# A change to a kernel

A Trainium2 kernel in raw Bass. Each change is traced through the code before it is run; then its result is given, and at the end why.

## The inputs

From the reference program:

~~~python
D_MODEL = 1024
BATCH = 1
SEQ = 1024
DEPTH = 2
DEC_BATCH = 8
DEC_SEQ = 1
PAST_LEN = 256
PAGE_SIZE = 128
N_A_LAYERS = DEPTH // 2
N_B_LAYERS = DEPTH - N_A_LAYERS
EXPAND = 2
D_INNER = EXPAND * D_MODEL
HEADDIM_A = 64
N_HEADS_A = D_INNER // HEADDIM_A
D_STATE = 128
N_GROUPS_A = 8
HEADS_PER_GROUP = N_HEADS_A // N_GROUPS_A
CONV_W = 4
CONV_DIM = D_INNER + 2 * N_GROUPS_A * D_STATE
IN_PROJ_A = D_INNER + CONV_DIM + N_HEADS_A
SSD_CHUNK = 128
DT_MIN = 0.001
DT_MAX = 0.1
HEAD_DIM_B = 64
N_HEADS_B = D_MODEL // (2 * HEAD_DIM_B)
QK_WIDTH_B = N_HEADS_B * 2 * HEAD_DIM_B
V_WIDTH_B = N_HEADS_B * 2 * HEAD_DIM_B
Q_BLOCK = 128
ROPE_THETA = 10000.0
D_FF = 4 * D_MODEL
DN_ALPHA = (2 * DEPTH) ** 0.25
DN_BETA = (8 * DEPTH) ** -0.25
LN_EPS = 1e-5
RMS_EPS = 1e-5
kernel_name = 'yoco_mamba2_diffattn_step'
~~~

The reference program's inputs, by name, type and shape:

~~~text
x_prompt: float32 [1, 1024, 1024]
x_sample: float32 [8, 1, 1024]
state_conv: float32 [1, 8, 3, 4096]
state_ssm: float32 [1, 8, 32, 64, 128]
cache_k: float32 [20, 128, 8, 2, 64]
cache_v: float32 [20, 128, 8, 128]
page_table: int32 [8, 2]
w_in_a: float32 [1, 1024, 6176]
conv_w_a: float32 [1, 4, 4096]
conv_b_a: float32 [1, 4096]
dt_bias_a: float32 [1, 32]
a_log_a: float32 [1, 32]
d_skip_a: float32 [1, 32]
norm_a: float32 [1, 2048]
w_out_a: float32 [1, 2048, 1024]
w_kv: float32 [1024, 2048]
w_q_b: float32 [1, 1024, 1024]
lambda_q1_b: float32 [1, 64]
lambda_k1_b: float32 [1, 64]
lambda_q2_b: float32 [1, 64]
lambda_k2_b: float32 [1, 64]
subln_b: float32 [1, 128]
w_o_b: float32 [1, 1024, 1024]
w_up: float32 [2, 1024, 4096]
w_down: float32 [2, 4096, 1024]
ln_g: float32 [2, 2, 1024]
ln_b: float32 [2, 2, 1024]
~~~

## The kernel

This version passes the check below. Parts that the changes do not touch are left out, as marked.

~~~python
import math
from contextlib import ExitStack
import numpy as np
import concourse.bass as bass
from concourse import mybir
F32 = mybir.dt.float32
F32R = mybir.dt.float32r
BF16 = mybir.dt.bfloat16
I32 = mybir.dt.int32
ALU = mybir.AluOpType
ACT = mybir.ActivationFunctionType
AX = mybir.AxisListType
P = 128
D = 1024
SEQ = 1024
NB = 8
T = SEQ + NB
NCH = 3
CW = T // NCH
KD = D // P
D_INNER = 2048
GN = 1024
HEADS_A = 32
GROUPS = 8
R = HEADS_A // GROUPS
CHUNK = 128
CHUNKS = SEQ // CHUNK
CONV_DIM = D_INNER + 2 * GN
# ... lines 29 to 31 left out
D_FF = 4096
PAST = 256
PAGES = PAST // P
PHYS = NB * PAGES * 5 // 4
ALPHA = 4.0 ** 0.25
# ... lines 37 to 39 left out
FFB = D_FF // 512
MIX_HEAD_JOBS, MIX_HEAD_UNITS = 6, 6
MIX_JOBS, MIX_UNITS = 4 + 8 + 2, 4 + 2 + 2
ATT_JOBS, ATT_UNITS = 3 + 8, 3 + 1
MLP_JOBS, MLP_UNITS = FFB * 12, FFB * 8
J_MIX, U_MIX = 1, 1
J_MLP0, U_MLP0 = J_MIX + GROUPS * MIX_JOBS, U_MIX + GROUPS * MIX_UNITS
J_ATT, U_ATT = J_MLP0 + MLP_JOBS, U_MLP0 + MLP_UNITS
J_MLP1, U_MLP1 = J_ATT + HEADS_B * ATT_JOBS, U_ATT + HEADS_B * ATT_UNITS
# ... lines 49 to 57 stand in the diff
        self.j, self.u = job0, unit0
        self.i, self.dj, self.du = i, jobs, units
    def job(self, n=1):
        j = self.i * self.dj + self.j
        self.j += n
        return j + 1, 3 * j
    def unit(self):
        u = self.u
        self.u += 1
        return u % 2, self.i * self.du + u + 1
def program(nc, a, o):
    with ExitStack() as ctx:
        def sb(name, shape, dt=F32, into=None):
            return (into or ctx).enter_context(nc.sbuf_tensor(name, shape, dt))
        def sem(name):
            return ctx.enter_context(nc.semaphore(name))
        xh = sb("xh", [P, KD, T], F32R)
        xl = sb("xl", [P, KD, T], F32R)
        acc = sb("acc", [P, KD, T])
# ... lines 77 to 81 left out
        wh, wl = [wh0, wh1], [wl0, wl1]
        ident = sb("ident", [P, P])
        ones = sb("ones", [P, 3, P])
# ... lines 85 to 90 stand in the diff
        xbc = sb("xbc", [P, 4, T], F32, m)
        zs = sb("zs", [P, 2, T], F32, m)
# ... lines 93 to 106 left out
        scv = sb("scv", [P, 4, 3, NB], F32, m)
        pall = sb("pall", [P, GROUPS, 24], F32, m)
        pg = sb("pg", [P, 24], F32, m)
        cnew = sb("cnew", [P, 4, 11], F32, m)
# ... lines 111 to 117 stand in the diff
        m.close()
        m = ctx.enter_context(ExitStack())
        dtx = sb("dtx", [HEADS_A, T + NB], F32, m)
        dtt = sb("dtt", [HEADS_A, T], F32, m)
        scanm = sb("scanm", [HEADS_A, T], F32, m)
# ... lines 123 to 128 stand in the diff
        ah = sb("ah", [P, 1, T], F32R, m)
        al = sb("al", [P, 1, T], F32R, m)
        ob = sb("ob", [P, T], F32, m)
# ... lines 132 to 139 left out
        pp = sb("pp", [P, 2048], F32, m)
# ... lines 141 to 149 left out
        subg = sb("subg", [P, 1], F32, m)
# ... lines 151 to 156 left out
        ssc = sb("ssc", [P, PAGES, 2, NB], F32, m)
        wsm = sb("wsm", [P, 3, NB], F32, m)
        m.close()
        m = ctx.enter_context(ExitStack())
# ... lines 161 to 170 stand in the diff
        csd = nc.dram_tensor("csd", [2, HEADS_A, T + NB], F32, kind="Internal").ap()
        kgat = nc.dram_tensor("kgat", [NB * PAGES, P, D], F32, kind="Internal").ap()
        vgat = nc.dram_tensor("vgat", [NB * PAGES, P, D], F32, kind="Internal").ap()
        raw_in = [sem("raw_in0"), sem("raw_in1")]
        w_split = sem("w_split")
        unit_begun = sem("unit_begun")
        chunk_full = sem("chunk_full")
        bank_free = [sem(f"bank_free{c}") for c in range(NCH)]
        names = """const_in attc_in x_in x_hi x_ready outs ptab_in gathered
            dt_raw dt_abs dt_exp dt_soft a_neg cs_hi cs_lo cs_stored tok_ps tok_cp end_ps cd_done dte_arg dte_exp tok_done
# ... lines 181 to 193 stand in the diff
        def _(sp):
            for u in range(2):
                sp.dma_start(wraw[:, u], a["wstream"][u]).then_inc(raw_in[u], 16)
            sp.dma_start(acc[:], a["xT"]).then_inc(s["x_in"], 16)
            for dst, name in ((ident, "ident"), (ones, "ones"), (lnp, "lnp"), (row127, "row127"),
                              (capm, "capm"), (pall, "par"), (a32, "a32"), (scanm, "scanm")):
                sp.dma_start(dst[:], a[name]).then_inc(s["const_in"], 16)
# ... lines 201 to 207 left out
            sp.wait_ge(s["outs"], 16 * N_OUTS)
        @block.gpsimd
        def _(pool):
            def split(slot, loaded, begun):
                pool.wait_ge(raw_in[slot], loaded)
                if begun is not None:
                    pool.wait_ge(unit_begun, begun)
                nc.gpsimd.tensor_tensor(wh[slot][:].rearrange("p k m -> p (k m)"), wraw[:, slot].rearrange("p k m -> p (k m)"),
                                        one[:].to_broadcast([P, 8 * P]), ALU.mult)
                pool.drain()
                nc.gpsimd.tensor_tensor(wl[slot][:], wraw[:, slot], wh[slot][:].bitcast(F32),
                                        ALU.subtract).then_inc(w_split, 1)
# ... lines 220 to 228 left out
        def _(pe):
# ... lines 230 to 241 left out
            def unit(at):
                slot, nth = at.unit()
                pe.wait_ge(w_split, nth)
                return slot
            def jobs(at, n, kt, rh, rlo):
                for j in range(n):
                    if (j * kt) % 8 == 0:
                        slot = unit(at)
                    credits, done = at.job()
                    for c in range(NCH):
                        chunk_of((slot, credits, done), c, j % (8 // kt), kt, rh, rlo)
            pe.wait_ge(s["x_ready"], KD)
# ... lines 254 to 258 left out
            for k, src in enumerate((cs, dtx)):
                for c in range(CHUNKS):
                    last = nc.tensor.transpose(aux[:, 0, (k * CHUNKS + c) * HEADS_A:(k * CHUNKS + c + 1) * HEADS_A],
                                               src[:, c * CHUNK:(c + 1) * CHUNK], ident[0:HEADS_A, 0:HEADS_A])
            last.then_inc(s["tok_ps"], 1)
# ... lines 264 to 279 stand in the diff
                    slot = unit(at)
                outs = []
                def out_jobs(first):
                    for j in (first, first + 1):
# ... lines 284 to 286 left out
                        credits, done = at.job()
# ... lines 288 to 293 left out
                for c in range(CHUNKS):
                    cols = slice(c * CHUNK, (c + 1) * CHUNK)
# ... lines 296 to 323 left out
                    mm(aux[:, 3, 256:512], bt[:], xe[:], start=True, stop=True).then_inc(s["ssd_b"], 1)
                    if c == S_STEP:
                        for t in range(2):
                            last = mm(aux[:, 4, t * 16:t * 16 + 16], selt[:, t], csg[:, SEQ:SEQ + 16], start=True, stop=True)
                        last.then_inc(s["bcs_full"], 1)
                    if S_STEP < c <= S_STEP + 4:
# ... lines 330 to 334 left out
                        for b in range(4):
                            col = SEQ + 4 * (k // 2) + b
                            last = mm(aux[:, 4, b * 128:(b + 1) * 128], xbc[:, 2 + k % 2, col:col + 1].to_broadcast([P, P]),
                                      ident[:], start=True, stop=True)
                        last.then_inc(s["bc_full"], 1)
            at = Place(J_MIX, U_MIX)
            project_group(at, 0, False)
            scan_group(at, 0, False)
            with pe.Fori(1, GROUPS) as n:
# ... lines 344 to 371 stand in the diff
                    down(at, 0, (hb + 2 * i) * 12 + 12)
                    up(at)
                    down(at, 1, (hb + 2 * i) * 12 + 24)
                at = Place(j0 + 4 + 24 * (FFB // 2 - 1), u0 + 4 + 16 * (FFB // 2 - 1))
# ... lines 376 to 381 left out
            def perm_of(nth):
                pe.wait_ge(s["raw_full"], nth)
                for c in range(NCH):
                    last = mm(aux[:, 2 + c, 0:CW], perm[:], raw[:, c * CW:(c + 1) * CW], start=True, stop=True)
                last.then_inc(s["perm_full"], 1)
            def project_head(at, n, new, fin):
# ... lines 388 to 396 left out
                if fin:
# ... lines 398 to 402 left out
                    last.then_inc(s["srow_full"], 1)
# ... lines 404 to 413 left out
                if fin:
                    pe.wait_ge(s["wsm_ready"], p + 1)
                    pe.wait_ge(s["pv_in"], 16 * p + 16)
                    for b in range(NB):
                        for g in range(PAGES):
                            last = mm(aux[:, 1, 32 + b:33 + b], past[:, b * PAGES + g], wsm[:, g, b:b + 1],
                                      start=(g == 0), stop=(g == PAGES - 1))
                    last.then_inc(s["so_full"], 1)
                if new:
# ... lines 423 to 431 stand in the diff
                        last = nc.tensor.transpose(aux[:, 3 + c // 4, (c % 4) * 128:(c % 4) * 128 + 128],
                                                   raw[:, c * 128:(c + 1) * 128], ident[:])
                    last.then_inc(s["vt_ps"], 1)
                if fin:
                    pe.wait_ge(s["a_lo"], p + 1)
                    jobs(at, 8, 1, ah, al)
            def attend(n):
                def scores(i):
                    rows = slice(i * 128, (i + 1) * 128)
                    width = (i + 1) * 128
                    for m_ in range(2):
# ... lines 443 to 455 left out
                        last.then_inc(s["s_full"], 1)
                def turn(i):
                    pe.wait_ge(s["w_ready"], 8 * n + i + 1)
                    for k in range(i + 1):
                        last = nc.tensor.transpose(jb[:, k // 4, (k % 4) * 128:(k % 4) * 128 + 128],
                                                   pp[:, k * 128:(k + 1) * 128], ident[:])
                    last.then_inc(s["wt_ps"], 1)
                def values(i):
                    pe.wait_ge(s["wt_ready"], 8 * n + i + 1)
                    for k in range(i + 1):
                        for p, (vv, ww) in enumerate(((vth, wth), (vtl, wth), (vth, wtl))):
                            last = mm(jb[:, 2, 0:128], vv[:, k], ww[:, k], start=(k == 0 and p == 0),
                                      stop=(k == i and p == 2))
                    last.then_inc(s["pv_full"], 1)
                pe.wait_ge(s["vt_ready"], n + 1)
                scores(0)
                for i in range(8):
                    if i < 7:
                        scores(i + 1)
                    if i:
                        values(i - 1)
# ... lines 477 to 483 stand in the diff
            attend(0)
            with pe.Fori(1, HEADS_B) as n:
                at = Place(J_ATT + 3 - ATT_JOBS, U_ATT + 3 - ATT_UNITS, n, ATT_JOBS, ATT_UNITS)
# ... lines 487 to 493 left out
        def _(act):
            af = nc.scalar.activation
            for b in range(NCH):
                act.sem_inc(bank_free[b], 1)
# ... lines 498 to 501 left out
            act.dma_start(o["conv_old"], a["conv_keep"]).then_inc(s["outs"], 16)
# ... lines 503 to 516 left out
            af(dtt[:], dtt[:], ACT.Ln, bias=1.0).then_inc(s["dt_exp"], 1)
            act.wait_ge(s["dt_soft"], 1)
            af(csh[:], cs[:], ACT.Copy).then_inc(s["cs_hi"], 1)
            act.wait_ge(s["tok_ps"], 1)
            af(tok[:, 0:2], aux[:, 0].rearrange("p (k c h) -> p k c h", k=2, c=CHUNKS), ACT.Copy).then_inc(s["tok_cp"], 1)
# ... lines 522 to 530 left out
            def take(c, done, dst, func, **kw):
                act.wait_ge(chunk_full, done + c + 1)
                af(dst, jb[:, c, 0:CW], func, **kw).then_inc(bank_free[c], 1)
            def norm_sums(p):
                for t in range(2):
                    act.wait_ge(s["yg_ready"], 2 * p + t + 1)
# ... lines 537 to 543 stand in the diff
                    af(yh[:, t], y[:, t], ACT.Copy).then_inc(s["y_hi"], 1)
            def project_group(at, n, fin):
                if fin:
                    norm_sums(n - 1)
                    act.wait_ge(s["ssd_b"], 8 * n)
                    act.wait_ge(s["s_out"], 32 * n)
# ... lines 550 to 552 left out
                for t in range(4):
                    _, done = at.job()
# ... lines 555 to 559 left out
                    if t == 0 and fin:
                        act.wait_ge(s["cnew_out"], 16 * n)
                    af(cnew[:, t], pre[:, t % 2, 4 + SEQ - 3:4 + T], ACT.Copy).then_inc(s["pre_full"], 1)
                    if t == 0 and fin:
# ... lines 564 to 570 stand in the diff
            def scan_group(at, n, out):
                if out:
                    at.job(8)
# ... lines 574 to 577 left out
                for c in range(CHUNKS):
# ... lines 579 to 581 left out
                    af(bt[:], aux[:, 2, 256:384], ACT.Copy).then_inc(s["bt_ready"], 1)
                    act.wait_ge(s["d_ready"], x + 1)
                    af(dm[:, 0], dm[:, 0], ACT.Exp).then_inc(s["e_ready"], 1)
                    for t, zc in Z_FILL.get(c, ()):
                        if zc == 0:
                            _, done = at.job()
# ... lines 588 to 597 left out
                    if c == S_STEP:
# ... lines 599 to 601 left out
                        af(dts[:], v[:, :, 8:16], ACT.Copy).then_inc(s["dec_ready"], 1)
                    if c == 7:
                        act.wait_ge(s["s_new"], n + 1)
                        for t in range(2):
                            act.dma_start(o["ssm_s"][:, bass.ds(2 * n + t, 1)].rearrange("p a b n -> p (a b) n"),
                                          pre[:, t, 4:4 + SEQ].rearrange("p (b n) -> p b n", b=NB)).then_inc(s["s_out"], 16)
                act.wait_ge(s["h_done"], 8 * n + 8)
                act.dma_start(o["ssm_p"][:, bass.ds(n, 1)].rearrange("p a q -> p (a q)"), hst[:]).then_inc(s["h_out"], 16)
# ... lines 610 to 612 left out
            with act.Fori(1, GROUPS) as n:
                at = Place(J_MIX + 6 - MIX_JOBS, 0, n, MIX_JOBS, 0)
                project_group(at, n, True)
                scan_group(at, n, True)
            norm_sums(GROUPS - 1)
# ... lines 618 to 654 stand in the diff
                    at.job(8)
                    act.wait_ge(s["relu_done"], hb + 2 * i + 1)
                    up(at, 0, hb + 2 * i + 2)
                    at.job(8)
                    act.wait_ge(s["relu_done"], hb + 2 * i + 2)
                up(Place(j0 + 4 + 24 * (FFB // 2 - 1), 0), 1, hb + FFB - 1)
            act.wait_ge(s["h_out"], 16 * GROUPS)
            act.wait_ge(s["s_out"], 32 * GROUPS)
            act.wait_ge(s["cnew_out"], 16 * GROUPS)
# ... lines 664 to 670 stand in the diff
            act.dma_start(lamv[:], a["lamv"].partition_broadcast(P)).then_inc(s["attc_in"], 16)
            act.wait_ge(s["gathered"], 16 * 2 * NB * PAGES)
            act.wait_ge(s["lam_sum"], 1)
            af(lam[:, 0:2], lam[:, 0:2], ACT.Exp).then_inc(s["lam_exp"], 1)
            def project_head(at, n, new, fin):
                p = n - 1
                if new:
                    _, done = at.job()
# ... lines 679 to 684 left out
                if new:
                    act.wait_ge(s["rope_done"], 2 * n + 1)
                    af(qh[:], rot[:], ACT.Copy).then_inc(s["qk_hi"], 1)
# ... lines 688 to 691 left out
                if new:
                    _, done = at.job()
# ... lines 694 to 697 left out
                    af(kh[:], rot[:], ACT.Copy).then_inc(s["qk_hi"], 1)
                    act.dma_start(o["kT"][:, bass.ds(n, 1)].rearrange("p a t -> p (a t)"), rot[:]).then_inc(s["k_out"], 16)
                if fin:
                    act.wait_ge(s["o_smp"], p + 1)
                    af(pp[:, 0:T], ob[:], ACT.Square).then_inc(s["osq_done"], 1)
                if new:
                    _, done = at.job()
# ... lines 705 to 711 stand in the diff
                    act.drain().then_inc(s["raw_v"], 1)
                    act.wait_ge(s["raw_v"], n + 1)
                    act.dma_start(o["vT"][:, bass.ds(n, 1)].rearrange("p a t -> p (a t)"), raw[:]).then_inc(s["v_out"], 16)
                    act.wait_ge(s["vt_ps"], n + 1)
                    af(vth[:], aux[:, 3:5].rearrange("p a (b c) -> p (a b) c", b=4), ACT.Copy).then_inc(s["vt_hi"], 1)
                if fin:
                    act.wait_ge(s["on_ready"], p + 1)
                    af(ah[:, 0], ob[:], ACT.Copy).then_inc(s["a_hi"], 1)
                    at.job(8)
            def attend(n):
                act.dma_start(past[:], kgat[:, :, bass.ds(n * P, P)].rearrange("g t d -> t g d")).then_inc(s["pk_in"], 16)
                def output(i):
                    act.wait_ge(s["pv_full"], 8 * n + i + 1)
                    af(ob[:, i * 128:(i + 1) * 128], jb[:, 2, 0:128], ACT.Copy).then_inc(s["o_ready"], 1)
# ... lines 726 to 760 left out
        def _(dve):
            tt, ts, stt = nc.vector.tensor_tensor, nc.vector.tensor_scalar, nc.vector.scalar_tensor_tensor
            drain = dve.drain
            def f(ap):
                return ap.bitcast(F32)
# ... lines 766 to 787 left out
            tt(csl[:], cs[:], f(csh[:]), ALU.subtract).then_inc(s["cs_lo"], 1)
# ... lines 789 to 794 left out
            def add_job(at, k):
                _, done = at.job()
                for c in range(NCH):
                    cols = slice(c * CW, (c + 1) * CW)
                    dve.wait_ge(chunk_full, done + c + 1)
                    tt(acc[:, k, cols], jb[:, c, 0:CW], acc[:, k, cols], ALU.add).then_inc(bank_free[c], 1)
            def accumulate(at):
# ... lines 802 to 807 stand in the diff
                w = lambda k: pg[:, 4 * t + k:4 * t + k + 1]
                ts(ct[:], src[:, 4:4 + T], w(3), pg[:, 16 + t:17 + t], ALU.mult, ALU.add)
# ... lines 810 to 818 left out
            def gate(p):
                for t in range(2):
                    tt(y[:, t], y[:, t], zs[:, t], ALU.mult)
                    drain().then_inc(s["yg_ready"], 1)
# ... lines 823 to 834 stand in the diff
                    dve.wait_ge(s["y_hi"], 2 * p + t + 1)
                    tt(yl[:, t], y[:, t], f(yh[:, t]), ALU.subtract).then_inc(s["y_lo"], 1)
            def project_group(n, fin):
                if fin:
                    gate(n - 1)
                nc.vector.tensor_copy(pg[:], pall[:, bass.ds(n, 1)].rearrange("p a k -> p (a k)"))
                drain()
                dve.wait_ge(s["scv_in"], 16 * n + 16)
# ... lines 843 to 851 stand in the diff
            two = lambda ap: ap.rearrange("p (t l) -> p t l", t=2)
            b4 = lambda ap: ap.unsqueeze(2).to_broadcast([P, 4, P])
# ... lines 854 to 926 left out
            with dve.Fori(1, GROUPS) as n:
                at = Place(J_MIX + 6 + 4 - MIX_JOBS, 0, n, MIX_JOBS, 0)
# ... lines 929 to 984 stand in the diff
                    down(at)
                    up(at, 0, hb + 2 * i + 2)
                    down(at)
# ... lines 988 to 994 stand in the diff
            dve.wait_ge(s["attc_in"], 16 * N_ATTC)
            tt(lamv[:, 0:2], lamv[:, 0:2], lamv[:, 2:4], ALU.mult)
            drain()
            nc.vector.tensor_reduce(lam[:, 0:2], lamv[:, 0:2], AX.X, ALU.add)
# ... lines 999 to 1007 left out
            cv = lambda ap: ap.rearrange("p (c w) -> p c w", c=NCH)
# ... lines 1009 to 1022 left out
            def project_head(at, n, new, fin):
# ... lines 1024 to 1063 left out
                if fin:
                    dve.wait_ge(s["o_ready"], 8 * p + 8)
                    if new:
                        rope(n, 1)
# ... lines 1068 to 1082 stand in the diff
                    tt(vtl[:], aux[:, 3:5].rearrange("p a (b c) -> p (a b) c", b=4), f(vth[:]), ALU.subtract)
                    drain().then_inc(s["vt_ready"], 1)
                if fin:
# ... lines 1086 to 1092 stand in the diff
                    tt(wtl[:, 0:i + 1], jb[:, 0:2].rearrange("p a (b c) -> p (a b) c", b=4)[:, 0:i + 1],
                       f(wth[:, 0:i + 1]), ALU.subtract)
                    drain().then_inc(s["wt_ready"], 1)
                for i in range(8):
                    width = (i + 1) * 128
                    for m_ in range(2):
                        e = 16 * n + 2 * i + m_
                        dve.wait_ge(s["s_full"], e + 1)
                        src = aux[:, 2 * m_:2 * m_ + 2].rearrange("p a b -> p (a b)")[:, 0:width]
                        nc.vector.tensor_reduce(st[:, 6 + m_:7 + m_], src, AX.X, ALU.max)
                        drain()
                        ts(st[:, m_:m_ + 1], st[:, 6 + m_:7 + m_], -SCALE, None, ALU.mult).then_inc(s["nmax_ready"], 1)
# ... lines 1105 to 1132 left out
    at = [0]
# ... lines 1134 to 1152 left out
        up = _tiles(w_up[layer])
# ... lines 1154 to 1176 left out
        order = [[2 * g, 2 * g + 1, 16 + g, 24 + g] for g in range(GROUPS)]
# ... lines 1178 to 1188 left out
    a32 = np.zeros((HEADS_A, 4), np.float32)
# ... lines 1190 to 1192 left out
    lnp = np.stack([f("ln_g").reshape(4, D), f("ln_b").reshape(4, D)], 1)
# ... lines 1194 to 1201 left out
    ones = np.zeros((P, 3, P), np.float32)
# ... lines 1203 to 1218 left out
    inv = (np.float32(10000.0) ** (-np.arange(half, dtype=np.float32) / half)).astype(np.float32)
# ... lines 1220 to 1257 left out
    new = np.zeros((CONV_DIM // P, P, 11), np.float32)
# ... lines 1259 to 1261 left out
    new = new.reshape(CONV_DIM, 11)
# ... lines 1263 to 1271 left out
~~~

## The check

Each version is built for the chip and then run in the instruction-level simulator with its race detector on. The run must end, and the outputs must be finite and agree with the reference within bounds. A version can fail by a data race, a semaphore race, a deadlock, NaN or inf, wrong values, a read of memory that it has not written, or a refusal by the build. The simulator fills memory that was never written with NaN and refuses most reads of bytes that still belong to an earlier tile. The race detector takes semaphore waits and drains, with what follows from them, as order. Queue order serves between TensorE's matmuls and transposes, except in the row-tile case below; on another engine it does not order a compute instruction's write after an earlier compute instruction's read, whatever the distance. It also counts as data races, when nothing orders them, two engines on one PSUM bank and 32-partition quadrant, reads included; two matmuls from different row tiles of one tiling mode into one bank and quadrant; and two Pool instructions in which different Q7 cores both read or both write the same 16 partitions, the cores being counted from each operand's start partition. A wait on an engine's compute instruction covers its earlier compute instructions. Most reads of SBUF or PSUM bytes last written under another tensor's name are refused, padding included.

## Change 1, to the kernel above

~~~diff
--- before.py
+++ after.py
@@ -49,9 +49,11 @@
 UNITS = U_MLP1 + MLP_UNITS
 Z_FILL = {3: ((0, 0),), 4: ((0, 1), (0, 2)), 5: ((1, 0),), 6: ((1, 1),), 7: ((1, 2),)}
 S_STEP = 2
+UP_ORDER = [(j, c) for j in range(4) for c in range(NCH)]
+UP_ORDER_AFTER_NORM = [(j, c) for c in range(NCH) for j in range(2)] + UP_ORDER[6:]
 N_CONST = 9
 N_ATTC = 8
-N_OUTS = 1 + KD
+N_OUTS = 1 + NCH
 class Place:
     def __init__(self, job0, unit0, i=0, jobs=0, units=0):
         assert units % 2 == 0
@@ -85,6 +87,7 @@
         lnp = sb("lnp", [P, 4, 2, KD])
         eps = sb("eps", [P, 1])
         one = sb("one", [P, 1])
+        rstd = sb("rstd", [P, 2, 9])
         m = ctx.enter_context(ExitStack())
         yh = sb("yh", [P, 2, T], F32R, m)
         yl = sb("yl", [P, 2, T], F32R, m)
@@ -111,7 +114,6 @@
         dec = sb("dec", [P, 2, 8], F32, m)
         dts = sb("dts", [P, 2, 8], F32, m)
         xdt = sb("xdt", [P, 2, 8], F32, m)
-        a32 = sb("a32", [HEADS_A, 4], F32, m)
         ct = sb("ct", [P, T], F32, m)
         st2 = sb("st2", [P, 512], F32, m)
         gn = sb("gn", [P, 2], F32, m)
@@ -123,6 +125,7 @@
         cs = sb("cs", [HEADS_A, T + NB], F32, m)
         csh = sb("csh", [HEADS_A, T + NB], F32R, m)
         csl = sb("csl", [HEADS_A, T + NB], F32R, m)
+        a32 = sb("a32", [HEADS_A, 4], F32, m)
         row127 = sb("row127", [P, P], F32, m)
         m.close()
         m = ctx.enter_context(ExitStack())
@@ -161,10 +164,10 @@
         hh = [sb(f"hh{b}", [P, 4, T], F32R, m) for b in range(2)]
         hl = [sb(f"hl{b}", [P, 4, T], F32R, m) for b in range(2)]
         rl = sb("rl", [P, 4, CW], F32, m)
+        ln0 = sb("ln0", [P, T], F32, m)
         m.close()
         m = ctx.enter_context(ExitStack())
-        ln0 = sb("ln0", [P, T], F32, m)
-        lnq = sb("lnq", [P, 2, T], F32, m)
+        lnq = sb("lnq", [P, 2, KD, CW], F32, m)
         m.close()
         jb = ctx.enter_context(nc.psum_tensor("jb", [P, NCH, 512], F32))
         aux = ctx.enter_context(nc.psum_tensor("aux", [P, 5, 512], F32))
@@ -181,13 +184,13 @@
             sel_done par_half csg_in scv_in cnew_full cnew_out pre_full conv_done tanh_done xbc_done z_full z_done bc_full bc_used a_hi a_lo
             h_zero ssd_in ssd_off ssd_b bt_ready e2_ready d_ready e_ready m_ready h_done h_out
             s_in bcs_full dec_ready bb_full cb_full s_new s_out
-            yg_ready sq_done sq_sum rms_full rms_sqrt yn_ready y_hi y_lo
+            yg_ready sq_done sq_sum rms_full rms_sqrt rms_inv rms_scale yn_ready y_hi y_lo
             relu_done h_sq h_ready
-            ln_sum ln_mu ln_cent ln_sq ln_add ln_var ln_std ln_norm ln_aff ln_hi ln_lo
+            ln_sum ln_mu ln_cent ln_sq ln_add ln_var ln_std ln_inv ln_scale ln_norm ln_hi ln_lo
             lam_sum lam_exp lam_done raw_full perm_full rope_done qk_hi qk_lo k_out raw_v vt_ps vt_hi vt_ready v_out
             s_full nmax_ready p_ready w_ready wt_ps wt_hi wt_ready pv_full o_ready
             qb_full pk_in ssc_ready qkn_ready srow_full snm_ready sexp_ready sp_ready wsm_full wsm_ready pv_in so_full o_smp
-            osq_done orms_full orms_sqrt on_ready""".split()
+            osq_done orms_full orms_sqrt orms_inv orms_scale on_ready""".split()
         s = {n: sem(n) for n in names}
         block = ctx.enter_context(nc.Block())
         @block.sync
@@ -264,16 +267,27 @@
             pe.wait_ge(s["tok_cp"], 1)
             mm(aux[:, 1, 0:256], row127[:], tok[:, 0].rearrange("p c h -> p (c h)"), start=True,
                stop=True).then_inc(s["end_ps"], 1)
-            def rms(p, full, summed, src, k):
+            def rms_sums(p, full, summed, src, k):
                 pe.wait_ge(s[summed], p + 1)
-                for c in range(NCH):
-                    last = mm(aux[:, c, 0:CW], ones[:, k], src[:, c * CW:(c + 1) * CW], start=True, stop=True)
+                for b in range(9):
+                    t0 = min(b * P, T - P)
+                    last = mm(aux[:, 0, b:b + 1], src[:, t0:t0 + P], ones[:, k, 0:1], start=True, stop=True)
                 last.then_inc(s[full], 1)
+            def rms_spread(p, scale, inv):
+                pe.wait_ge(s[inv], p + 1)
+                for b in range(9):
+                    first = 0 if b < 8 else P - NB
+                    last = mm(aux[:, b // 4, (b % 4) * P:(b % 4) * P + P - first],
+                              rstd[:, 1, b:b + 1].to_broadcast([P, P]), ident[:, first:P], start=True, stop=True)
+                last.then_inc(s[scale], 1)
             def project_group(at, n, fin):
                 jobs(at, 1, KD, xh, xl)
                 if fin:
-                    rms(n - 1, "rms_full", "sq_sum", zs[:, 0], 1)
-                jobs(at, 3, KD, xh, xl)
+                    rms_sums(n - 1, "rms_full", "sq_sum", zs[:, 0], 1)
+                jobs(at, 1, KD, xh, xl)
+                if fin:
+                    rms_spread(n - 1, "rms_scale", "rms_inv")
+                jobs(at, 2, KD, xh, xl)
             def scan_group(at, n, out):
                 if out:
                     pe.wait_ge(s["y_lo"], 2 * n)
@@ -344,28 +358,61 @@
                 at = Place(J_MIX + 6 - MIX_JOBS, U_MIX + 6 - MIX_UNITS, n, MIX_JOBS, MIX_UNITS)
                 project_group(at, n, True)
                 scan_group(at, n, True)
-            rms(GROUPS - 1, "rms_full", "sq_sum", zs[:, 0], 1)
+            rms_sums(GROUPS - 1, "rms_full", "sq_sum", zs[:, 0], 1)
+            rms_spread(GROUPS - 1, "rms_scale", "rms_inv")
             pe.wait_ge(s["y_lo"], 2 * GROUPS)
             jobs(Place(J_MLP0 - 8, U_MLP0 - 2), 8, 2, yh, yl)
+            blocks = ((0, 0), (P, 0), (CW - P, 3 * P - CW))
             def layer_norm(l):
-                pe.wait_ge(s["ln_sum"], l + 1)
                 for c in range(NCH):
-                    last = mm(aux[:, c, 0:CW], ones[:, 0], ln0[:, c * CW:(c + 1) * CW], start=True, stop=True)
-                last.then_inc(s["ln_mu"], 1)
-                pe.wait_ge(s["ln_add"], 8 * l + 8)
+                    pe.wait_ge(s["ln_sum"], 3 * l + c + 1)
+                    mm(aux[:, c, 0:CW], ones[:, 0], ln0[:, c * CW:(c + 1) * CW], start=True, stop=True).then_inc(s["ln_mu"], 1)
+                def variance(c):
+                    pe.wait_ge(s["ln_add"], 3 * l + c + 1)
+                    for b, (t0, _) in enumerate(blocks):
+                        for k in range(4):
+                            last = mm(aux[:, c, 500 + b:501 + b], lnq[:, c % 2, k, t0:t0 + P], ones[:, 0, 0:1],
+                                      start=(k == 0), stop=(k == 3))
+                    last.then_inc(s["ln_var"], 1)
+                def spread(c):
+                    pe.wait_ge(s["ln_inv"], 3 * l + c + 1)
+                    for b, (t0, skip) in enumerate(blocks):
+                        last = mm(aux[:, c, t0 + skip:t0 + P], rstd[:, 1, 3 * c + b:3 * c + b + 1].to_broadcast([P, P]),
+                                  ident[:, skip:P], start=True, stop=True)
+                    last.then_inc(s["ln_scale"], 1)
+                variance(0)
+                spread(0)
+                variance(1)
+                spread(1)
+                variance(2)
+                spread(2)
+            def jobs_after_norm(at, l):
+                places = [(unit(at), *at.job()) for _ in range(2)]
                 for c in range(NCH):
-                    last = mm(aux[:, c, 0:CW], ones[:, 0], ln0[:, c * CW:(c + 1) * CW], start=True, stop=True)
-                last.then_inc(s["ln_var"], 1)
+                    pe.wait_ge(s["ln_lo"], 3 * l + c + 1)
+                    for j in range(2):
+                        slot, credits, _ = places[j]
+                        bank = (2 * c + j) % 3
+                        pe.wait_ge(bank_free[bank], places[0][1] + (2 * c + j) // 3)
+                        cols = slice(c * CW, (c + 1) * CW)
+                        for k in range(KD):
+                            for w, x, p in ((wh, xh, 0), (wh, xl, 1), (wl, xh, 2)):
+                                last = mm(jb[:, bank, 0:CW], w[slot][:, k], x[:, k, cols],
+                                          start=(k == 0 and p == 0), stop=(k == KD - 1 and p == 2))
+                                if k == 0 and p == 0 and (c, j) in ((0, 0), (2, 1)):
+                                    last.then_inc(unit_begun, 1)
+                        last.then_inc(chunk_full, 1)
             def mlp(layer):
                 j0, u0 = ((J_MLP0, U_MLP0), (J_MLP1, U_MLP1))[layer]
-                pe.wait_ge(s["ln_lo"], 8 * (2 * layer + 1))
                 hb = layer * FFB
                 def up(at):
                     jobs(at, 4, KD, xh, xl)
                 def down(at, b, nth):
                     pe.wait_ge(s["h_ready"], nth)
                     jobs(at, 8, 4, hh[b], hl[b])
-                up(Place(j0, u0))
+                at = Place(j0, u0)
+                jobs_after_norm(at, 2 * layer)
+                jobs(at, 2, KD, xh, xl)
                 with pe.Fori(0, FFB // 2 - 1) as i:
                     at = Place(j0 + 4, u0 + 4, i, 24, 16)
                     up(at)
@@ -423,9 +470,12 @@
                     vp = (unit(at), *at.job())
                     chunk_of(vp, 0, 0, KD, xh, xl)
                 if fin:
-                    rms(p, "orms_full", "osq_done", pp, 2)
+                    rms_sums(p, "orms_full", "osq_done", pp, 2)
                 if new:
                     chunk_of(vp, 1, 0, KD, xh, xl)
+                if fin:
+                    rms_spread(p, "orms_scale", "orms_inv")
+                if new:
                     chunk_of(vp, 2, 0, KD, xh, xl)
                     pe.wait_ge(s["raw_v"], n + 1)
                     for c in range(8):
@@ -477,7 +527,7 @@
                     turn(i)
                 values(7)
                 pe.wait_ge(s["o_ready"], 8 * n + 8)
-            pe.wait_ge(s["ln_lo"], 16)
+            pe.wait_ge(s["ln_lo"], 6)
             pe.wait_ge(s["attc_in"], 16 * N_ATTC)
             at = Place(J_ATT, U_ATT)
             project_head(at, 0, True, False)
@@ -537,7 +587,7 @@
                     af(zs[:, t], y[:, t], ACT.Square).then_inc(s["sq_done"], 1)
             def norm_root(p):
                 act.wait_ge(s["rms_full"], p + 1)
-                af(zs[:, 1].rearrange("p (c w) -> p c w", c=NCH), aux[:, 0:3, 0:CW], ACT.Sqrt, bias=eps[:]).then_inc(s["rms_sqrt"], 1)
+                af(rstd[:, 0], aux[:, 0, 0:9], ACT.Sqrt, bias=eps[:]).then_inc(s["rms_sqrt"], 1)
             def norm_hi(p):
                 for t in range(2):
                     act.wait_ge(s["yn_ready"], 2 * p + t + 1)
@@ -564,7 +614,7 @@
                         norm_root(n - 1)
                     act.wait_ge(s["conv_done"], 4 * n + t + 1)
                     af(pre[:, t % 2, 4:4 + T], ct[:], ACT.Tanh).then_inc(s["tanh_done"], 1)
-                    if t == 0 and fin:
+                    if t == 1 and fin:
                         norm_hi(n - 1)
                 act.wait_ge(s["pre_full"], 4 * n + 4)
                 act.dma_start(o["conv_new"][:, bass.ds(n, 1)].rearrange("p a t k -> p (a t) k"), cnew[:]).then_inc(s["cnew_out"], 16)
@@ -618,37 +668,47 @@
             norm_root(GROUPS - 1)
             norm_hi(GROUPS - 1)
             def layer_norm(l):
-                for k in range(KD):
-                    act.wait_ge(s["ln_cent"], 8 * l + k + 1)
-                    if k >= 2:
-                        act.wait_ge(s["ln_add"], 8 * l + k - 1)
-                    af(lnq[:, k % 2], acc[:, k], ACT.Square).then_inc(s["ln_sq"], 1)
-                act.wait_ge(s["ln_var"], l + 1)
-                af(lnq[:, 0].rearrange("p (c w) -> p c w", c=NCH), aux[:, 0:3, 0:CW], ACT.Sqrt, bias=eps[:]).then_inc(s["ln_std"], 1)
-                for k in range(KD):
-                    act.wait_ge(s["ln_norm"], 8 * l + k + 1)
-                    af(acc[:, k], acc[:, k], ACT.Identity, scale=lnp[:, l, 0, k:k + 1], bias=lnp[:, l, 1, k:k + 1]).then_inc(s["ln_aff"], 1)
-                    if l < 3:
-                        act.drain()
-                        af(xh[:, k], acc[:, k], ACT.Copy).then_inc(s["ln_hi"], 1)
-                    else:
-                        act.wait_ge(s["ln_aff"], 8 * l + k + 1)
-                        act.dma_start(o["yT"][:, k], acc[:, k]).then_inc(s["outs"], 16)
+                def squares(c, g):
+                    act.wait_ge(s["ln_cent"], 6 * l + 2 * c + g + 1)
+                    if c == 2:
+                        act.wait_ge(s["ln_var"], 3 * l + 1)
+                    af(lnq[:, c % 2, 4 * g:4 * g + 4], acc[:, 4 * g:4 * g + 4, c * CW:(c + 1) * CW], ACT.Square).then_inc(s["ln_sq"], 1)
+                def root(c):
+                    act.wait_ge(s["ln_var"], 3 * l + c + 1)
+                    af(rstd[:, 0, 3 * c:3 * c + 3], aux[:, c, 500:503], ACT.Sqrt, bias=eps[:]).then_inc(s["ln_std"], 1)
+                def shift(c):
+                    for k in range(KD):
+                        act.wait_ge(s["ln_norm"], 24 * l + 8 * c + k + 1)
+                        cols = slice(c * CW, (c + 1) * CW)
+                        dst = xh if l < 3 else acc
+                        af(dst[:, k, cols], acc[:, k, cols], ACT.Identity, bias=lnp[:, l, 1, k:k + 1]).then_inc(s["ln_hi"], 1)
+                    if l == 3:
+                        act.wait_ge(s["ln_hi"], 24 * l + 8 * c + 8)
+                        act.dma_start(o["yT"][:, :, c * CW:(c + 1) * CW], acc[:, :, c * CW:(c + 1) * CW]).then_inc(s["outs"], 16)
+                for c in (0, 1):
+                    for g in (0, 1):
+                        squares(c, g)
+                root(0)
+                root(1)
+                for g in (0, 1):
+                    squares(2, g)
+                root(2)
+                for c in range(NCH):
+                    shift(c)
             def mlp(layer):
                 j0 = (J_MLP0, J_MLP1)[layer]
                 hb = layer * FFB
-                def up(at, b, block_):
-                    for j in range(4):
-                        _, done = at.job()
-                        for c in range(NCH):
-                            e = block_ * 12 + j * 3 + c
-                            slot = (j * 3 + c) % 4
-                            if not isinstance(e, int) or e >= 4:
-                                act.wait_ge(s["h_ready"], e - 3)
-                            take(c, done, rl[:, slot], ACT.Relu)
-                            act.drain()
-                            af(hh[b][:, j, c * CW:(c + 1) * CW], rl[:, slot], ACT.Square).then_inc(s["h_sq"], 1)
-                up(Place(j0, 0), 0, hb)
+                def up(at, b, block_, order=UP_ORDER):
+                    _, done = at.job(4)
+                    for x, (j, c) in enumerate(order):
+                        e = block_ * 12 + x
+                        if not isinstance(e, int) or e >= 4:
+                            act.wait_ge(s["h_ready"], e - 3)
+                        act.wait_ge(chunk_full, done + x + 1)
+                        af(rl[:, x % 4], jb[:, x % 3, 0:CW], ACT.Relu).then_inc(bank_free[x % 3], 1)
+                        act.drain()
+                        af(hh[b][:, j, c * CW:(c + 1) * CW], rl[:, x % 4], ACT.Square).then_inc(s["h_sq"], 1)
+                up(Place(j0, 0), 0, hb, UP_ORDER_AFTER_NORM)
                 with act.Fori(0, FFB // 2 - 1) as i:
                     at = Place(j0 + 4, 0, i, 24, 0)
                     up(at, 1, hb + 2 * i + 1)
@@ -664,7 +724,7 @@
             layer_norm(0)
             mlp(0)
             layer_norm(1)
-            act.wait_ge(s["ln_lo"], 16)
+            act.wait_ge(s["ln_lo"], 6)
             for dst, name in ((cos, "cos"), (sin, "sin"), (perm, "perm"), (mbf, "mbf"), (subg, "subg"),
                               (half, "half"), (pair, "pair")):
                 act.dma_start(dst[:], a[name]).then_inc(s["attc_in"], 16)
@@ -705,7 +765,7 @@
                     take(0, done, raw[:, 0:CW], ACT.Copy)
                 if fin:
                     act.wait_ge(s["orms_full"], p + 1)
-                    af(pp[:, 0:T].rearrange("p (c w) -> p c w", c=NCH), aux[:, 0:3, 0:CW], ACT.Sqrt, bias=eps[:]).then_inc(s["orms_sqrt"], 1)
+                    af(rstd[:, 0], aux[:, 0, 0:9], ACT.Sqrt, bias=eps[:]).then_inc(s["orms_sqrt"], 1)
                 if new:
                     for c in (1, 2):
                         take(c, done, raw[:, c * CW:(c + 1) * CW], ACT.Copy)
@@ -802,6 +862,20 @@
                 for k in range(KD):
                     add_job(at, k)
                 drain()
+            def accumulate_last(at):
+                for k in range(KD):
+                    _, done = at.job()
+                    for c in range(NCH):
+                        cols = slice(c * CW, (c + 1) * CW)
+                        dve.wait_ge(chunk_full, done + c + 1)
+                        tt(acc[:, k, cols], jb[:, c, 0:CW], acc[:, k, cols], ALU.add).then_inc(bank_free[c], 1)
+                        drain()
+                        if k == 1:
+                            tt(ln0[:, cols], acc[:, 0, cols], acc[:, 1, cols], ALU.add)
+                        elif k > 1:
+                            last = tt(ln0[:, cols], ln0[:, cols], acc[:, k, cols], ALU.add)
+                            if k == KD - 1:
+                                last.then_inc(s["ln_sum"], 1)
             def conv(n, t):
                 dve.wait_ge(s["pre_full"], 4 * n + t + 1)
                 src = pre[:, t % 2]
@@ -823,12 +897,14 @@
                 dve.wait_ge(s["sq_done"], 2 * p + 2)
                 tt(zs[:, 0], zs[:, 0], zs[:, 1], ALU.add)
                 drain().then_inc(s["sq_sum"], 1)
+            def invert(p, root, inv):
+                dve.wait_ge(s[root], p + 1)
+                nc.vector.reciprocal(rstd[:, 1], rstd[:, 0])
+                drain().then_inc(s[inv], 1)
             def norm(p):
-                dve.wait_ge(s["rms_sqrt"], p + 1)
-                nc.vector.reciprocal(zs[:, 1], zs[:, 1])
-                drain()
+                dve.wait_ge(s["rms_scale"], p + 1)
                 for t in range(2):
-                    stt(y[:, t], y[:, t], gn[:, t:t + 1], zs[:, 1], ALU.mult, ALU.mult)
+                    stt(y[:, t], y[:, t], gn[:, t:t + 1], aux[:, 0:3].rearrange("p a b -> p (a b)")[:, 0:T], ALU.mult, ALU.mult)
                     drain().then_inc(s["yn_ready"], 1)
             def norm_lo(p):
                 for t in range(2):
@@ -843,9 +919,11 @@
                 for t in range(4):
                     conv(n, t)
                     if t == 0 and fin:
+                        invert(n - 1, "rms_sqrt", "rms_inv")
+                    if t == 1 and fin:
                         norm(n - 1)
                     silu(n, t)
-                    if t == 0 and fin:
+                    if t == 1 and fin:
                         norm_lo(n - 1)
             hd = lambda ap: ap.unsqueeze(2).to_broadcast([P, R, HD])
             v4 = lambda ap: ap.rearrange("p (r q) -> p r q", r=R)
@@ -929,56 +1007,74 @@
                 project_group(n, True)
                 scan_group(at, n, True)
             gate(GROUPS - 1)
+            invert(GROUPS - 1, "rms_sqrt", "rms_inv")
             norm(GROUPS - 1)
             norm_lo(GROUPS - 1)
-            accumulate(Place(J_MLP0 - 8, 0))
+            dve.wait_ge(s["h_out"], 16 * GROUPS)
+            dve.wait_ge(s["cnew_out"], 16 * GROUPS)
+            dve.wait_ge(s["s_out"], 32 * GROUPS)
+            accumulate_last(Place(J_MLP0 - 8, 0))
             def layer_norm(l):
-                tt(ln0[:], acc[:, 0], acc[:, 1], ALU.add)
-                for k in range(2, KD):
+                def centre(c):
+                    dve.wait_ge(s["ln_mu"], 3 * l + c + 1)
+                    for g in (0, 1):
+                        v = acc[:, 4 * g:4 * g + 4, c * CW:(c + 1) * CW]
+                        tt(v, v, aux[:, c, 0:CW].unsqueeze(1).to_broadcast([P, 4, CW]), ALU.subtract).then_inc(s["ln_cent"], 1)
+                def add_squares(c):
+                    dve.wait_ge(s["ln_sq"], 6 * l + 2 * c + 2)
+                    tt(lnq[:, c % 2, 0:4], lnq[:, c % 2, 0:4], lnq[:, c % 2, 4:8], ALU.add).then_inc(s["ln_add"], 1)
+                def invert_root(c):
+                    dve.wait_ge(s["ln_std"], 3 * l + c + 1)
+                    nc.vector.reciprocal(rstd[:, 1, 3 * c:3 * c + 3], rstd[:, 0, 3 * c:3 * c + 3]).then_inc(s["ln_inv"], 1)
+                def scale(c):
+                    dve.wait_ge(s["ln_scale"], 3 * l + c + 1)
+                    for k in range(KD):
+                        v = acc[:, k, c * CW:(c + 1) * CW]
+                        stt(v, v, lnp[:, l, 0, k:k + 1], aux[:, c, 0:CW], ALU.mult, ALU.mult).then_inc(s["ln_norm"], 1)
+                def low(c):
+                    if l < 3:
+                        for k in range(KD):
+                            cols = slice(c * CW, (c + 1) * CW)
+                            dve.wait_ge(s["ln_hi"], 24 * l + 8 * c + k + 1)
+                            last = stt(xl[:, k, cols], acc[:, k, cols], lnp[:, l, 1, k:k + 1], f(xh[:, k, cols]), ALU.add, ALU.subtract)
+                        last.then_inc(s["ln_lo"], 1)
+                drain()
+                centre(0)
+                centre(1)
+                add_squares(0)
+                centre(2)
+                invert_root(0)
+                add_squares(1)
+                drain()
+                scale(0)
+                invert_root(1)
+                add_squares(2)
+                low(0)
+                scale(1)
+                invert_root(2)
+                low(1)
+                scale(2)
+                low(2)
+                if l < 3:
                     drain()
-                    tt(ln0[:], ln0[:], acc[:, k], ALU.add)
-                drain().then_inc(s["ln_sum"], 1)
-                dve.wait_ge(s["ln_mu"], l + 1)
-                cv = lambda ap: ap.rearrange("p (c w) -> p c w", c=NCH)
-                for k in range(KD):
-                    tt(cv(acc[:, k]), cv(acc[:, k]), aux[:, 0:3, 0:CW], ALU.subtract).then_inc(s["ln_cent"], 1)
-                for k in range(KD):
-                    dve.wait_ge(s["ln_sq"], 8 * l + k + 1)
-                    if k == 0:
-                        nc.vector.tensor_copy(ln0[:], lnq[:, 0])
-                    else:
-                        tt(ln0[:], ln0[:], lnq[:, k % 2], ALU.add)
-                    drain().then_inc(s["ln_add"], 1)
-                dve.wait_ge(s["ln_std"], l + 1)
-                nc.vector.reciprocal(lnq[:, 1], lnq[:, 0])
-                drain()
-                for k in range(KD):
-                    tt(acc[:, k], acc[:, k], lnq[:, 1], ALU.mult).then_inc(s["ln_norm"], 1)
-                if l < 3:
                     for k in range(KD):
-                        dve.wait_ge(s["ln_hi"], 8 * l + k + 1)
-                        tt(xl[:, k], acc[:, k], f(xh[:, k]), ALU.subtract)
-                        drain().then_inc(s["ln_lo"], 1)
-                        ts(acc[:, k], acc[:, k], ALPHA, None, ALU.mult)
+                        ts(acc[:, k], acc[:, k], lnp[:, l, 1, k:k + 1], ALPHA, ALU.add, ALU.mult)
                     drain()
             def mlp(layer):
                 j0 = (J_MLP0, J_MLP1)[layer]
                 hb = layer * FFB
-                def up(at, b, block_):
+                def up(at, b, block_, order=UP_ORDER):
                     at.job(4)
-                    for j in range(4):
-                        for c in range(NCH):
-                            e = block_ * 12 + j * 3 + c
-                            slot = (j * 3 + c) % 4
-                            dve.wait_ge(s["h_sq"], e + 1)
-                            tt(rl[:, slot], rl[:, slot], rl[:, slot], ALU.mult)
-                            drain()
-                            tt(hl[b][:, j, c * CW:(c + 1) * CW], rl[:, slot], f(hh[b][:, j, c * CW:(c + 1) * CW]),
-                               ALU.subtract).then_inc(s["h_ready"], 1)
+                    for x, (j, c) in enumerate(order):
+                        cols = slice(c * CW, (c + 1) * CW)
+                        dve.wait_ge(s["h_sq"], block_ * 12 + x + 1)
+                        tt(rl[:, x % 4], rl[:, x % 4], rl[:, x % 4], ALU.mult)
+                        drain()
+                        tt(hl[b][:, j, cols], rl[:, x % 4], f(hh[b][:, j, cols]), ALU.subtract).then_inc(s["h_ready"], 1)
                 def down(at):
                     accumulate(at)
                     drain().then_inc(s["relu_done"], 1)
-                up(Place(j0, 0), 0, hb)
+                up(Place(j0, 0), 0, hb, UP_ORDER_AFTER_NORM)
                 with dve.Fori(0, FFB // 2 - 1) as i:
                     at = Place(j0 + 4, 0, i, 24, 0)
                     up(at, 1, hb + 2 * i + 1)
@@ -988,7 +1084,7 @@
                 at = Place(j0 + 4 + 24 * (FFB // 2 - 1), 0)
                 up(at, 1, hb + FFB - 1)
                 down(at)
-                down(at)
+                accumulate_last(at)
             layer_norm(0)
             mlp(0)
             layer_norm(1)
@@ -1068,15 +1164,14 @@
                     dve.wait_ge(s["so_full"], p + 1)
                     tt(ob[:, SEQ:T], aux[:, 1, 32:40], smp[:, 2], ALU.add)
                     drain().then_inc(s["o_smp"], 1)
+                    invert(p, "orms_sqrt", "orms_inv")
                 if new:
                     at.job(3)
                     dve.wait_ge(s["raw_v"], n + 1)
                     nc.vector.tensor_copy(smp[:, 2], raw[:, SEQ:T])
                 if fin:
-                    dve.wait_ge(s["orms_sqrt"], p + 1)
-                    nc.vector.reciprocal(pp[:, 0:T], pp[:, 0:T])
-                    drain()
-                    stt(ob[:], ob[:], subg[:, 0:1], pp[:, 0:T], ALU.mult, ALU.mult)
+                    dve.wait_ge(s["orms_scale"], p + 1)
+                    stt(ob[:], ob[:], subg[:, 0:1], aux[:, 0:3].rearrange("p a b -> p (a b)")[:, 0:T], ALU.mult, ALU.mult)
                     drain().then_inc(s["on_ready"], 1)
                 if new:
                     dve.wait_ge(s["vt_hi"], n + 1)
@@ -1086,7 +1181,10 @@
                     dve.wait_ge(s["a_hi"], p + 1)
                     tt(al[:, 0], ob[:], f(ah[:, 0]), ALU.subtract)
                     drain().then_inc(s["a_lo"], 1)
-                    accumulate(at)
+                    if new:
+                        accumulate(at)
+                    else:
+                        accumulate_last(at)
             def attend(n):
                 def low(i):
                     dve.wait_ge(s["wt_hi"], 8 * n + i + 1)
~~~

### Trace

1. Diff, in order.
 - Constants: `UP_ORDER`, `UP_ORDER_AFTER_NORM`, `N_OUTS` = 1 + 3.
 - Buffers: `rstd` new. `a32` moves to the dt overlay. `ln0` moves behind `rl`. `lnq` becomes [P,2,8,344].
 - Semaphores: `rms_inv`, `rms_scale`, `ln_inv`, `ln_scale`, `orms_inv` and `orms_scale` added; `ln_aff` removed.
 - PE: `rms` splits into `rms_sums` and `rms_spread`. `layer_norm` works per chunk in aux banks 0 to 2. `jobs_after_norm` replaces the first two up jobs and uses `w_split`, `unit_begun`, `bank_free` and `chunk_full`. Two rms calls in `project_head`. `ln_lo` 16 becomes 6.
 - ACT: small square roots, `norm_hi` at t = 1, a new `layer_norm`, and `up` with an order and banks `x % 3`.
 - DVE: `accumulate_last`, `invert`, `norm` reading PSUM, a new `layer_norm`, three DMA waits before the last mix accumulation.

2. Overlays. `lnq` takes 2·8·344·4 = 22016 bytes from the overlay start, against 3·4128 = 12384 before for `ln0` and `lnq`. It covers `yh`, `yl` and part of `xbc`, or `hh`. ACT first writes it after `ln_cent`, which follows `ln_mu`, which follows the earlier matmuls on PE. `ln0` starts at 66048 + 5504 = 71552, beyond `rl`. In the mix stage the added `h_out`, `cnew_out` and `s_out` waits cover the output DMAs. At the attention stage the matching offsets and the waits on `k_out` and `v_out` lie in left-out lines, so that place stays undecided.

3. `a32`, with 16 bytes per partition, sits before `row127` in the dt overlay. Could the shift put `row127` on `pall`, which is loaded at the start? The printed dt tensors total about 25 KB, while `pall` lies after `yh`, `yl`, `xbc` and `zs`, that is, past 41280. The shift is too small to matter on the printed sizes.

4. RMS. For b = 0..8, `t0` is 0, 128, ..., then min(1024, 904) = 904. The square root reads `aux[:, 0, 0:9]`, DVE inverts, and PE spreads: b = 5 goes to bank 1, columns 128:256; b = 8 has `first` = 120 and writes bank 2, columns 0:8, which are tokens 1024..1031. The flattened aux read `[0:T]` matches. Each of `rms_sqrt`, `rms_inv` and `rms_scale` rises once per p. PE overwrites the sums only after `rms_inv`, which follows ACT's read. Each DVE instruction has one PSUM tensor input, within the PSUM page's limit.

5. Norm per chunk. `ln_cent` gives 6 per norm, two per chunk; `squares(2, g)` waits for `6l + 5 + g` and for `ln_var` ≥ 3l + 1, so PE has finished with `lnq[:, 0]`. Blocks (0,0), (128,0), (216,40) cover 0..343. Bank c columns 500..502 do not meet 0..343. `spread(c)` writes bank c only after `ln_inv`, which follows the square root's read and DVE's `centre`. `ln_hi` is 24 per norm, `ln_lo` 3 for l = 0, 1, 2; the thresholds 6 and `3*l + c + 1` fit.

6. Banks after the norm. x = 2c + j runs 0..5 on banks 0,1,2,0,1,2, and the credit is `places[0][1] + x // 3`. ACT takes bank `x % 3` at `done + x + 1` and frees it. Jobs 2 and 3 continue at x = 6. These counts agree.

7. Weight slots. `U_MLP0` = 1 + 8·8 = 65. The preceding out jobs use units 63 and 64. In `jobs_after_norm`, `places = [(unit(at), *at.job()) for _ in range(2)]` calls `unit` twice before any matmul is emitted. The calls put `pe.wait_ge(s...)`-style waits through `pe.wait_ge(w_split, nth)`: unit 65 (slot 1) with nth 66, unit 66 (slot 0) with nth 67. Both waits stand at the head of PE's stream for this function.

8. Who raises `w_split` to 67? Pool's `split` for unit 66 ends with `.then_inc(w_split, 1)`, and it first runs `pool.wait_ge(unit_begun, begun)`. Unit 66 goes to slot 0, which unit 64 reads. Unit 64 is read until the last out-job chunk. The exact `begun` and the increment inside `chunk_of` are in left-out lines, so the question is: can the split of 66 be allowed before unit 65 begins?

9. The semaphore's meaning can be taken from printed lines. `unit_begun` is named for a start, and the new code raises it on a first matmul, `k == 0 and p == 0`, at (0,0) and at (2,1). The (2,1) place is the first matmul after unit 65's last use, (2,0). So a start tells Pool that the preceding unit is over; a start of unit u frees the slot of u − 1 for u + 1. There are only two slots, `wh0` and `wh1`, and `split` writes directly into them. For units 0..65 begun the count is 66, and unit 66's split needs exactly that 66th increment: with `unit_begun` raised on starts, its increment on a matmul of unit 65 is the first one to show that unit 64's reads are over. A lower threshold would let Pool overwrite weights still being read.

10. Run by hand. PE finishes unit 64; `unit_begun` is 65. Pool has split unit 65 (its threshold 65 came from unit 64's start), so `w_split` is 66. PE passes the first `unit` call and stops at `w_split` ≥ 67. Pool waits for `unit_begun` ≥ 66. The 66th increment sits on the (0,0) first matmul, behind PE's wait. Neither moves. In the previous `jobs` the second `unit(at)` came after all three chunks of the first job, by which time the start increment had been issued.

11. Could another increment break the cycle? `layer_norm` on PE raises none, and the first trip of `up` comes later. If the hidden `chunk_of` instead signalled a unit's end, the (0,0) increment would free slot 1 while unit 65 is still being read: a race rather than a pass.

12. Forecast: the double weight wait at the first MLP makes PE and Pool wait for each other on every schedule, before the undecided attention overlay is reached. The uncertainty is the left-out `begun` value; the two-slot argument leaves it little room. A hang is expected.

Verdict before the run: it deadlocks (chance of passing: 8 in 100).

### Result

The version deadlocked.

~~~text
DeadlockException: Deadlock detected!
simulate(): machine quiescent with 8 timeline(s) still parked — deadlock:
  Core 0: PL waits for PE, PE waits for PL.
  The program has branches, so an instruction said to be still to come may never run.
  Core 0: PL is stuck at I-119 (TensorTensor, kernel.py:218): unit_begun (Sem103) is 65 and must be >= 66. PE I-2030 (Matmult, kernel.py:400) would add 1, but comes 1 instruction after I-2029, where PE is stuck; 71 more instructions would add to it.
  Core 0: PE is stuck at I-2029 (EventSemaphore, just before kernel.py:400): w_split (Sem102) is 66 and must be >= 67. PL I-121 (TensorTensor, kernel.py:221) adds 1 on each pass of its loop, and PL is stuck in that loop at I-119; 2 more instructions would add to it.
  Core 0: SP is stuck at I-14285 (FusedRegOps, just before kernel.py:208): w_split (Sem102) is 66 and must be >= 67. PL I-121 (TensorTensor, kernel.py:221) adds 1 on each pass of its loop, and PL is stuck in that loop at I-119; 2 more instructions would add to it.
  Core 0: DVE is stuck at I-11931 (TensorTensor, kernel.py:1071): h_sq (Sem176) is 0 and must be >= 1. ACT I-9633 (Activation, kernel.py:710) would add 1, but comes 2 instructions after I-9631, where ACT is stuck; 95 more instructions would add to it.
  Core 0: ACT is stuck at I-9631 (Activation, kernel.py:708): chunk_full (Sem104) is 339 and must be >= 340. PE I-2053 (Matmult, kernel.py:400) would add 1, but comes 24 instructions after I-2029, where PE is stuck; 35
~~~

## Trying a fix

Step 10 found this fault: PE waits for `w_split` 67, now 66, in the second `unit(at)` of `places`; Pool waits for `unit_begun` 66, now 65. Taking each place inside the `c == 0` pass puts the `(0, 0)` matmuls before that second wait and keeps the order by chunk.

~~~diff
--- before.py
+++ after.py
@@ -388,8 +388,10 @@
                 spread(2)
             def jobs_after_norm(at, l):
-                places = [(unit(at), *at.job()) for _ in range(2)]
+                places = []
                 for c in range(NCH):
                     pe.wait_ge(s["ln_lo"], 3 * l + c + 1)
                     for j in range(2):
+                        if c == 0:
+                            places.append((unit(at), *at.job()))
                         slot, credits, _ = places[j]
                         bank = (2 * c + j) % 3
~~~

The first matmul at `(0, 0)` raises `unit_begun` to 66 before PE asks for `w_split` 67, so Pool can split unit 66. The increment at `(2, 1)` still follows the last read of unit 65. Job numbers, credits and banks stay the same. The first layer norm ran through, but the overlay of `ln0` and `lnq` on the attention tensors rests on left-out lines and could hide a race, which is the main risk. Chance of passing: 70 in 100.

The patched version deadlocked.

~~~text
DeadlockException: Deadlock detected!
simulate(): machine quiescent with 42 timeline(s) still parked — deadlock:
  core 0 I-126: parked on SemWait { wait: SyncWait { sync_type: semaphore, id: 103, ant_name: Some("unit_begun"), wait_mode: sem_ge_reg, wait_value: None, wait_reg: Some("Pool_tmp_123") }, receive_overhead_ns: 35 }
  core 0 I-127: parked on DeviceAcquire { device: Engine { engine: Pool, component: WAIT_STAGE }, role: OTHER, parts: DeviceParts { mask: 65535, mode: 0 } }
  core 0 I-13826: parked on SemWait { wait: SyncWait { sync_type: semaphore, id: 176, ant_name: Some("h_sq"), wait_mode: sem_ge_reg, wait_value: None, wait_reg: Some("DVE_tmp_13823") }, receive_overhead_ns: 7 }
  core 0 I-13827: parked on DeviceAcquire { device: Engine { engine: DVE, component: WAIT_STAGE }, role: OTHER, parts: DeviceParts { mask: 65535, mode: 0 } }
[cut]
~~~

### A second try, on top of the first

The run shows the first cycle gone: Pool now waits on `unit_begun` with a threshold in a register, and DVE waits on `h_sq` the same way, so inside a loop. The message is cut, so PE and ACT are not shown. A second fault was hidden. In DVE's `mlp`, each `down` raises `relu_done`, and `layer_norm` does not. The change replaced the last `down(at)` by `accumulate_last(at)`, which raises only `ln_sum`. Layer 0 then gives 6 + 1 = 7 instead of 8. In layer 1, `hb` is 8: the first `down` makes 8, and ACT waits for `hb + 2 * i + 1` = 9. It never reaches `up(at, 0, hb + 2 * i + 2)`, so DVE lacks `h_sq`, and PE and Pool likely stop behind them. The eighth increment must return. It belongs in the `mlp` tail, since the mix and attention stages also use `accumulate_last`.

~~~diff
--- before.py
+++ after.py
@@ -1088,4 +1088,5 @@
                 down(at)
                 accumulate_last(at)
+                drain().then_inc(s["relu_done"], 1)
             layer_norm(0)
             mlp(0)
~~~

Layer 0 again ends with `relu_done` at 8, so the first `down` of layer 1 brings 9 and the second 10, as ACT's waits ask. The drain adds no access to memory and waits on no other engine. What remains is the rest of layer 1, the last norm with its three output DMAs, and any race over the `ln0` and `lnq` overlays that rests on left-out lines. That keeps some doubt. Chance of passing: 77 in 100.

The patched version passed the check.

The last run confirms both patches together on the simulator; it was not run on a chip, and the `relu_done` line had no run alone. Together they cure both faults and keep the whole change; the added drain orders nothing new, since the next `layer_norm` begins with one. The second cause needs two corrections. `accumulate_last` raises not "only `ln_sum`" but also `bank_free[c]`. The increment need not return either: ACT's two `relu_done` waits, lowered by one in layer 1, would also do.

## Why change 1 failed

The deciding rule comes from the code and the message: two weight slots, and the split of unit u + 1 waits until unit u has begun. In the earlier kernel `jobs` was protected, because its second `unit(at)` came after all three chunks of the first job. A chip would hang too: the hang page of the Trainium skill lists unsatisfiable semaphore waits as a cause.

The second fault has its own rule: a semaphore that runs on across both layers must gain in each layer what the later thresholds assume.

The trace in hindsight. The forecast was right: the version hung at the predicted place. Steps 7 to 10 decided it and hold against the message. Steps 8 and 9 rested on the left-out `begun` value, inferred from the two slots; the message's threshold for Pool bears that inference out, and with it the reading of `unit_begun` as a start, against step 11's alternative.

The failing run did not reach the attention overlay left undecided in step 2. The patched version ran through it and passed. The trace named no second fault: step 1 lists `accumulate_last` but does not count the lost `relu_done` increment, which the run of the first try brought out.

To carry over. When a change gathers waits for several prefetched weight units ahead of the work, check that the increment which lets the producer fill the next slot is not issued behind those waits; and when a call that increments is replaced, recount the totals behind later thresholds.
